# A change to a kernel

A Trainium2 kernel in Tile for eight cores. Each change is traced through the code before it is run; then its result is given, and at the end why.

## The inputs

From the reference program:

~~~python
D_MODEL = 1024
BATCH = 1
SEQ = 512
DEPTH = 1
CONV_DIM = 512
CONV_WIDTH = 31
GLA_HEADS = 4
GLA_DK = 128
GLA_DV = 256
GLA_LOWRANK = 16
GLA_TAU = 16.0
GLA_CHUNK = 64
QK_DIM = GLA_HEADS * GLA_DK
V_DIM = GLA_HEADS * GLA_DV
N_BRANCH = 2
N_GROUPS = 4
EXPERTS_PER_GROUP = 8
N_EXPERTS = N_GROUPS * EXPERTS_PER_GROUP
TOP_K = 2
D_EXPERT = 512
EPS = 1e-6
N_MOD = 6
IN_SIZES = (2 * CONV_DIM, QK_DIM, QK_DIM, V_DIM, V_DIM, GLA_LOWRANK, N_BRANCH * D_MODEL)
IN_DIM = 2 * CONV_DIM + 2 * QK_DIM + 2 * V_DIM + GLA_LOWRANK + N_BRANCH * D_MODEL
kernel_name = "hybrid_conv_gla_hmoe_adaln_block"
_drawn_inputs = setup_float32
def setup_float32(seed: int = 0) -> dict:
    key = jax.random.key(0)
    ks = jax.random.split(key, 32)
    f32 = jnp.float32
    L, D = DEPTH, D_MODEL
    def nrm(k, shape, scale):
        return jax.random.normal(k, shape, f32) * scale
    def gain(k, shape):
        return 1.0 + 0.05 * jax.random.normal(k, shape, f32)
    return {
        "x": jax.random.normal(ks[0], (BATCH, SEQ, D), f32),
        "c": jax.random.normal(ks[1], (BATCH, D), f32),
        "w_ada": nrm(ks[2], (L, D, N_MOD * D), 0.5 * D ** -0.5),
        "b_ada": nrm(ks[3], (L, N_MOD * D), 0.02),
        "g_norm1": gain(ks[4], (L, D)),
        "w_in": nrm(ks[5], (L, D, IN_DIM), D ** -0.5),
        "w_dw": nrm(ks[6], (L, CONV_WIDTH, 1, CONV_DIM), CONV_WIDTH ** -0.5),
        "b_dw": nrm(ks[7], (L, CONV_DIM), 0.02),
        "g_conv_ln": gain(ks[8], (L, CONV_DIM)),
        "b_conv_ln": nrm(ks[9], (L, CONV_DIM), 0.02),
        "w_conv_pw": nrm(ks[10], (L, CONV_DIM, D), CONV_DIM ** -0.5),
        "b_conv_pw": nrm(ks[11], (L, D), 0.02),
        "w_a2": nrm(ks[12], (L, GLA_LOWRANK, QK_DIM), GLA_LOWRANK ** -0.5),
        "b_a2": nrm(ks[13], (L, QK_DIM), 0.02),
        "g_gla_norm": gain(ks[14], (L, V_DIM)),
        "w_gla_o": nrm(ks[15], (L, V_DIM, D), V_DIM ** -0.5),
        "w_out": nrm(ks[16], (L, D, D), D ** -0.5),
        "g_norm2": gain(ks[17], (L, D)),
        "w_router_g": nrm(ks[18], (L, D, N_GROUPS), D ** -0.5),
        "b_router_g": nrm(ks[19], (L, N_GROUPS), 0.01),
        "w_router_e": nrm(ks[20], (L, D, N_EXPERTS), D ** -0.5),
        "b_router_e": nrm(ks[21], (L, N_EXPERTS), 0.01),
        "w1": nrm(ks[22], (L, N_EXPERTS, D, D_EXPERT), D ** -0.5),
        "w3": nrm(ks[23], (L, N_EXPERTS, D, D_EXPERT), D ** -0.5),
        "w2": nrm(ks[24], (L, N_EXPERTS, D_EXPERT, D), D_EXPERT ** -0.5),
        "w_ada_f": nrm(ks[25], (D, 2 * D), 0.5 * D ** -0.5),
        "b_ada_f": nrm(ks[26], (2 * D,), 0.02),
        "g_final": gain(ks[27], (D,)),
    }
def setup_float32(seed=0):
    import zlib
    import numpy as np
    out = dict(_drawn_inputs(seed))
    spreads = {}
    factors = {'b_ada': 3.148,
     'g_norm1': 4.174,
     'b_dw': 8.0,
     'g_conv_ln': 6.823,
     'b_conv_ln': 23.778,
     'b_conv_pw': 23.677,
     'b_a2': 8.0,
     'g_gla_norm': 7.477,
     'g_norm2': 3.353,
     'b_router_g': 8.0,
     'b_router_e': 31.064}
    for name, (base, spread) in spreads.items():
        noise = np.random.default_rng([zlib.crc32(name.encode()), seed]).standard_normal(out[name].shape)
        drawn = base * np.exp(spread * noise) if base else spread * noise
        out[name] = __import__('jax').numpy.asarray(drawn.astype(out[name].dtype))
    for name, factor in factors.items():
        out[name] = (out[name] * factor).astype(out[name].dtype)
    return out
def setup_inputs():
    return {k: jnp.asarray(v).astype(jnp.bfloat16) for k, v in setup_float32(0).items()}
~~~

## The kernel

This version passes the check below. Parts that the changes do not touch are left out, as marked.

~~~python
import numpy as np
import concourse.bass as bass
import concourse.tile as tile
from concourse import mybir
F32, F16, BF = mybir.dt.float32, mybir.dt.float16, mybir.dt.bfloat16
AF = mybir.ActivationFunctionType
OP = mybir.AluOpType
G8 = [list(range(8))]
ALL = ("core_a", "core_b", "hbm")
D, S, CAP = 1024, 512, 64
EPS = 1e-6
def input_shard_spec():
    return {
        "c": (None, ALL),
        "w_ada": (None, ALL, None),
        "w_ada_f": (ALL, None),
        "w_dw": (None, None, None, ALL),
        "b_dw": (None, ALL),
        "g_conv_ln": (None, ALL),
        "b_conv_ln": (None, ALL),
        "w_conv_pw": (None, None, ALL),
        "b_conv_pw": (None, ALL),
# ... lines 23 to 29 left out
    }
def _pack(cols, dt):
    off, parts, o = {}, [], 0
    for k, v in cols.items():
        off[k] = (o, v.shape[1])
        o += v.shape[1]
        parts.append(v)
    return np.concatenate(parts, 1).astype(dt), off
def _consts():
# ... lines 39 to 51 left out
    a = {
# ... lines 53 to 62 left out
        "pos": np.tile((np.arange(64)[:, None] < np.arange(64)[None, :]) * 1.0, (2, 2)),
        "iota": np.tile(np.arange(1, CAP + 1)[None, :], (128, 1)),
# ... lines 65 to 70 left out
class Pin:
    def __init__(self, eng, tc):
        self._e, self._tc = eng, tc
    def __getattr__(self, n):
        f = getattr(self._e, n)
        def g(*a, **k):
            r = f(*a, **k)
            if hasattr(r, "ins"):
                self._tc.keep_in_program_order(r)
            return r
        return g
def kernel(tc: tile.TileContext, ins: dict, outs: list) -> None:
    nc = tc.nc
    V, A, T, P, SP = (Pin(e, tc) for e in (nc.vector, nc.scalar, nc.tensor, nc.gpsimd, nc.sync))
# ... lines 85 to 97 left out
    ):
        def t(shape, dt, name, tag=None, bufs=1):
            return sb.tile(shape, dt, name=name, tag=tag or name, bufs=bufs)
        def tmp(name, p=128, dt=F32):
            return sb.tile([p, 512], dt, name=name, tag="tmp", bufs=8)
        def ps(shape, dt=F32, name="p"):
            return pp.tile(shape, dt, name=name, tag="ps", bufs=8)
        loads = []
        def after(load, what):
            tc.add_manual_dep(load.ins, what.ins.name, mybir.DependencyInfo(mybir.DependencyClass.Sync, mybir.DependencyReason.DATA), reason="order of exchanges and loads")
        def ld(out_, in_, window=4):
            r_ = SP.dma_start(out=out_, in_=in_)
            if window and len(loads) >= window:
                tc.add_manual_dep(r_.ins, loads[-window].ins.name, mybir.DependencyInfo(mybir.DependencyClass.Sync, mybir.DependencyReason.DATA), reason="paced")
            if window:
                loads.append(r_)
            return r_
# ... lines 115 to 119 left out
        yr = [oga[:, 4 * i:4 * i + 4].rearrange("p a (b f) -> p (a b) f", b=2).bitcast(BF) for i in range(2)]
        u2a = t([128, 8, 512], F16, "u2a")
        u2r = u2a[:]
# ... lines 123 to 141 left out
        dm = t([1, 1], F32, "dm")
        def table(func):
            A.activation(out=dm[:], in_=eps[0:1], func=func)
        V.memset(eps[:], EPS)
# ... lines 146 to 151 left out
        w_in = ins["w_in"]
        def win(c0, n):
            return w_in[0, :, bass.ds(c0, n)].rearrange("(k p) f -> p k f", p=128)
        wqk = t([128, 8, 256], BF, "wqk", tag="w2_1")
        wv = t([128, 8, 256], BF, "wv", tag="w3_1")
        wcr = t([128, 2, 8, 128], BF, "wcr")
# ... lines 158 to 168 left out
        P.dma_start(out=vt[8:9, :], in_=ins["g_gla_norm"][:, :])
        P.dma_start(out=vt[9:10, :], in_=ins["b_conv_pw"][:, :])
        for n_, k_ in enumerate(("b_dw", "g_conv_ln", "b_conv_ln")):
            P.dma_start(out=vt[10 + n_:11 + n_, :].rearrange("o (t f) -> o t f", t=2), in_=ins[k_].unsqueeze(1).to_broadcast([1, 2, 64]) if hasattr(ins[k_], "unsqueeze") else ins[k_][:, :].unsqueeze(1).to_broadcast([1, 2, 64]))
        P.dma_start(out=vt[16:32, 0:64], in_=ins["w_dw"][0, 0:31:2, 0, :])
        P.dma_start(out=vt[17:32, 64:128], in_=ins["w_dw"][0, 1:31:2, 0, :])
        cc_cm = tc.collective(replica_groups=G8, shared_outs=[x_[:] for x_ in shared], sems=16)
        cc = cc_cm.__enter__()
        sems = iter(cc.sems)
        def gather(dst, src, pat):
            s = next(sems)
            inc = cc.remote_dma_broadcast_einops(dst, src, remote_sem=s, repeat=pat)
            cc.wait_inc(s, inc, acquire=[dst])
        def a2a(dst, src, pat):
            s = next(sems)
            inc = cc.remote_dma_broadcast_einops(dst, src, remote_sem=s, rearrange=pat)
            cc.wait_inc(s, inc, acquire=[dst])
        wz = ps([128, 512], name="wz")
        def warm(n):
            for _ in range(n):
                T.matmul(wz[:], lhsT=ident, rhs=cA[:, 0:512], start=True, stop=True)
        warm(6)
        th = t([128, 1], F32, "cth")
        A.activation(out=th[:], in_=csb[:], func=AF.Tanh, scale=0.5)
        ch = t([128, 1], F32, "chalf")
        V.tensor_scalar(out=ch[:], in0=csb[:], scalar1=0.5, scalar2=None, op0=OP.mult)
        ca = t([128, 1], F32, "ca")
        V.scalar_tensor_tensor(out=ca[:], in0=th[:], scalar=1.0, in1=ch[:], op0=OP.add, op1=OP.mult)
        ca32 = t([128, 32], F16, "ca32")
        V.tensor_copy(out=ca32[:], in_=ca[:].to_broadcast([128, 32]))
        ARS = AF.Abs_reciprocal_sqrt
        def mod_partial(wt, dst, eng=None):
            pm = ps([128, 512], name="pm")
            for j in range(4):
                last = T.matmul(pm[32 * j:32 * j + 32, :], lhsT=ca32[:], rhs=wt[:, 512 * j:512 * j + 512], start=True, stop=True, tile_position=(0, 32 * j))
            if eng is V:
                V.tensor_copy(out=dst, in_=pm[:])
            else:
                A.copy(out=dst, in_=pm[:])
            return last
# ... lines 209 to 215 left out
        nrm = lambda a, b: A.activation(out=rsx[:, a:b], in_=ssx[:, a:b], func=ARS, scale=1.0 / D, bias=eps[:])
        def norm(i):
            V.tensor_scalar(out=xn[:, i], in0=x_sb[:, i], scalar1=rsx[:, i:i + 1], scalar2=None, op0=OP.mult)
        sq_a(0)
# ... lines 220 to 242 left out
        A.activation(out=xn[:, 1], in_=x_sb[:, 1], func=AF.Copy, scale=rsx[:, 1:2])
# ... lines 244 to 247 left out
        xT = [ps([128, 2, 512], F16, name=f"pt{kk}") for kk in range(4)]
        def transposes(i):
            for k in range(8):
                T.transpose(xT[k // 2][:, k % 2, 128 * i:128 * i + 128], xn[:, i, 128 * k:128 * k + 128], ident)
# ... lines 252 to 255 left out
        A.copy(out=vT[:], in_=pvt[:])
# ... lines 257 to 271 left out
        V.scalar_tensor_tensor(out=A1[:].rearrange("p (j i) -> p j i", j=2), in0=pv[:, 2:4, :], scalar=1.0, in1=g1s.rearrange("p (j i) -> p j i", j=2), op0=OP.add, op1=OP.mult)
        V.tensor_copy(out=sh1[:].rearrange("p (j i) -> p j i", j=2), in_=pv[:, 0:2, :])
# ... lines 274 to 280 left out
        V.tensor_scalar(out=lgh[:, 0:2], in0=vT[:, 11:13], scalar1=0.5, scalar2=None, op0=OP.mult)
        V.tensor_scalar(out=lgh[:, 2:3], in0=vT[:, 11:12], scalar1=-0.5, scalar2=None, op0=OP.mult)
        V.tensor_scalar(out=gh[:], in0=ggl, scalar1=0.5, scalar2=None, op0=OP.mult)
# ... lines 284 to 297 left out
        w2t = [None] * 4
        def ld1(tile_, w, e):
            src = ins[w][0, e].rearrange("(k p) f -> p k f", p=128)
            k_, f_ = src.shape[1:]
            for j in range(k_):
                for c in range(0, f_, 512):
                    ld(tile_[:, j, c:c + 512], src[:, j, c:c + 512], 7)
# ... lines 305 to 318 left out
        for hf in range(2):
# ... lines 320 to 329 left out
        w2t[0] = t([128, 4, 1024], BF, "w2_0b", tag="w2_0")
        ld1(w2t[0], "w2", 0)
        w2t[1] = t([128, 4, 1024], BF, "w2_1b", tag="w2_1")
# ... lines 333 to 341 left out
        w2t[2] = t([128, 4, 1024], BF, "w2_2b", tag="w2_2")
        ld1(w2t[2], "w2", 2)
        w2t[3] = t([128, 4, 1024], BF, "w2_3b", tag="w2_3")
        ld1(w2t[3], "w2", 3)
        expert_loads = loads[-96:]
        def projT(w, c0, name, order=range(8), mid=None):
            p_ = ps([128, 512], name=name)
            for n_, k in enumerate(order):
                T.matmul(p_[:], lhsT=w[:, k, c0:c0 + 128], rhs=uT[:, k], start=(n_ == 0), stop=(n_ == 7))
                if n_ == 3 and mid is not None:
                    mid()
            return p_
        pq = projT(wqk, 0, "pq", (0, 4, 1, 2, 5, 3, 6, 7))
        pa = ps([128, 512], name="pa1")
        for kk in range(2):
            for j in range(4):
                T.matmul(pa[32 * j:32 * j + 32, :], lhsT=wa1p[:, 2 * j + kk, :], rhs=uT[:, 2 * j + kk], start=(kk == 0), stop=(kk == 1), tile_position=(0, 32 * j))
        a1 = t([128, 512], F16, "a1")
        table(AF.Softplus)
        A.activation(out=a1[:], in_=pa[:], func=AF.Identity, bias=kA["e16"])
        pg = ps([128, 4, 128], name="pg")
        ls = t([128, 4, 128], F16, "ls")
        def decay_logits():
            for i in range(4):
                T.matmul(pg[:, i], lhsT=a1[:, 128 * i:128 * i + 128], rhs=wa2f[:], start=True, stop=True)
        pc = projT(wcg, 0, "pc", mid=decay_logits)
        A.activation(out=ls[:], in_=pg[:], func=AF.Softplus, scale=-1.0)
        table(AF.Exp)
        sg = tmp("sg", 64)
        A.activation(out=sg[:], in_=pc[64:128, :], func=AF.Tanh, scale=0.5)
        V.scalar_tensor_tensor(out=zp[0:64, 30:542], in0=sg[:], scalar=1.0, in1=pc[0:64, :], op0=OP.add, op1=OP.mult)
        dg = t([128, 16, 64], F16, "dg")
        P.tensor_tensor(out=dg[:], in0=kA["dident"].unsqueeze(1).to_broadcast([128, 16, 64]), in1=vT[:, 16:32].unsqueeze(2).to_broadcast([128, 16, 64]), op=OP.mult)
        P.tensor_copy(out=zp[64:128, 31:543], in_=zp[0:64, 30:542])
# ... lines 376 to 390 left out
        V.tensor_copy(out=bsm[:], in_=pb[:, :, 63:64])
        c2s = (slice(0, 2), slice(2, 4))
        for c2 in c2s:
            V.tensor_tensor(out=bc[:, c2], in0=pb[:, c2], in1=bsm[:, c2].to_broadcast([128, 2, 128]), op=OP.subtract)
            V.tensor_scalar(out=bc[:, c2], in0=bc[:, c2], scalar1=40.0, scalar2=-40.0, op0=OP.min, op1=OP.max)
        el = tmp("el")[:, 0:384].rearrange("p (c i) -> p c i", c=3)
        A.activation(out=e1[:, 0:2], in_=bc[:, 0:2], func=AF.Exp)
        A.activation(out=e2[:, 0:2], in_=bc[:, 0:2], func=AF.Exp, scale=-1.0)
        A.activation(out=el, in_=prv[:], func=AF.Exp)
        A.activation(out=e1[:, 2:4], in_=bc[:, 2:4], func=AF.Exp)
        A.activation(out=e2[:, 2:4], in_=bc[:, 2:4], func=AF.Exp, scale=-1.0)
        A.activation(out=em[:, 0].unsqueeze(2), in_=bsm[:], func=AF.Exp)
        A.activation(out=em[:, 1].unsqueeze(2), in_=pb[:, :, 127:128], func=AF.Exp)
        pz = ps([128, 256], name="pz")
        for m in range(16):
            for th_ in range(2):
                T.matmul(pz[64 * th_:64 * th_ + 64, :], lhsT=dg[:, m, :], rhs=zp[:, 2 * m + 256 * th_:2 * m + 256 * th_ + 256], start=(m == 0), stop=(m == 15), tile_position=(0, 64 * th_))
        pkt = ps([128, 3, 128], name="pkt")
        for i in range(3):
            for k in range(8):
                T.matmul(pkt[:, i], lhsT=uT[:, k, 128 * i:128 * i + 128], rhs=wqk[:, k, 128:256], start=(k == 0), stop=(k == 7))
        klt = t([128, 3, 128], F16, "klt")
        for c2 in c2s:
            V.scalar_tensor_tensor(out=qe[:, c2], in0=pq3[:, c2], scalar=128 ** -0.5, in1=e1[:, c2], op0=OP.mult, op1=OP.mult)
            V.tensor_tensor(out=ke[:, c2], in0=pk3[:, c2], in1=e2[:, c2], op=OP.mult)
        zc = t([128, 256], F16, "zc")
        A.activation(out=zc[:], in_=pz[:], func=AF.Identity, scale=0.5, bias=bdw)
        zq = t([128, 256], BF, "zq")
        A.activation(out=zq[:], in_=zc[:], func=AF.Square)
        V.tensor_tensor(out=klt[:], in0=pkt[:], in1=el, op=OP.mult)
# ... lines 421 to 424 left out
        V.tensor_tensor(out=aT[:], in0=pat[:], in1=kA["mask"].unsqueeze(1).to_broadcast([128, 4, 128]), op=OP.mult)
        pl = [ps([64, 256], name=f"pl{th_}") for th_ in range(2)]
        for si, zs in enumerate((zc, zq)):
            for th_ in range(2):
                T.matmul(pl[th_][32 * si:32 * si + 32, :], lhsT=kA["mean"][64 * th_:64 * th_ + 64, :], rhs=zs[64 * th_:64 * th_ + 64, :], start=True, stop=True, tile_position=(64 * th_, 32 * si))
        lns = t([64, 512], F16, "lns")
        for th_ in range(2):
# ... lines 432 to 434 left out
        P.tensor_copy(out=idb[:], in_=ident)
        iotaM = t([128, CAP, 32], F16, "iotaM")
        P.tensor_copy(out=iotaM[:], in_=kA["iota"].unsqueeze(2).to_broadcast([128, CAP, 32]))
        v = t([128, 4, 256], F16, "v")
        for i2 in range(2):
# ... lines 440 to 444 left out
        for g in range(3):
            mod_partial(wa2x[:, 2048 * g:2048 * g + 2048] if g < 2 else waf, msr[:, g], A if g == 1 else V)
        gather(modr2[:], msr[0:128:32], "R p g f -> S (R p g) f")
        pst = ps([128, 4, 2], name="pst")
# ... lines 449 to 452 left out
        for i in range(3):
            T.matmul(pu[:, i] if i < 2 else pu2[:], lhsT=klt[:, i], rhs=v[:, i], start=True, stop=True)
        Ss = tmp("Ss")[:].rearrange("p (c i) -> p c i", c=2)
        Ts = [tmp(f"Ts{i}")[:, 0:256] for i in range(3)]
# ... lines 457 to 459 left out
        A.copy(out=st[:], in_=pst[:])
        V.tensor_copy(out=u0, in_=pu[:, 0])
        I32 = mybir.dt.int32
        va, ny, nb = (t([128, 4], F32, n_) for n_ in ("va", "ny", "nb"))
        y8 = t([128, 8], F16, "y8")
        muv, ex2 = st[:, :, 0], st[:, :, 1]
        P.tensor_tensor(out=va[:], in0=muv, in1=muv, op=OP.mult)
        P.tensor_tensor(out=va[:], in0=ex2, in1=va[:], op=OP.subtract)
        P.tensor_scalar(out=va[:], in0=va[:], scalar1=0.0, scalar2=EPS, op0=OP.max, op1=OP.add)
        V.tensor_scalar(out=ny[:].bitcast(I32), in0=va[:].bitcast(I32), scalar1=1, scalar2=None, op0=OP.logical_shift_right)
        V.tensor_scalar(out=ny[:].bitcast(I32), in0=ny[:].bitcast(I32), scalar1=-1, scalar2=0x5F3759DF, op0=OP.mult, op1=OP.add)
        for it in range(2):
            P.tensor_tensor(out=nb[:], in0=ny[:], in1=ny[:], op=OP.mult)
            P.tensor_tensor(out=nb[:], in0=nb[:], in1=va[:], op=OP.mult)
            P.tensor_scalar(out=nb[:], in0=nb[:], scalar1=-0.5, scalar2=1.5, op0=OP.mult, op1=OP.add)
            P.tensor_tensor(out=ny[:] if it < 1 else y8[:, 0:4], in0=ny[:], in1=nb[:], op=OP.mult)
        P.tensor_tensor(out=y8[:, 4:8], in0=muv, in1=y8[:, 0:4], op=OP.mult)
        A.activation(out=Ts[0], in_=pu[:, 0], func=AF.Copy, scale=emm[:, 1:2])
        V.scalar_tensor_tensor(out=Ss[:, 0], in0=u0, scalar=eml[:, 1:2], in1=pu[:, 1], op0=OP.mult, op1=OP.add)
        A.activation(out=Ts[1], in_=Ss[:, 0], func=AF.Copy, scale=emm[:, 2:3])
        V.scalar_tensor_tensor(out=Ss[:, 1], in0=Ss[:, 0], scalar=eml[:, 2:3], in1=pu2[:], op0=OP.mult, op1=OP.add)
        A.activation(out=Ts[2], in_=Ss[:, 1], func=AF.Copy, scale=emm[:, 3:4])
        pr = projT(wr_, 0, "pr")
        ths = tmp("ths")
        A.activation(out=ths[:], in_=pr[:], func=AF.Tanh, scale=0.5)
        sr = tmp("sr")
        V.scalar_tensor_tensor(out=sr[:], in0=ths[:], scalar=1.0, in1=pr[:], op0=OP.add, op1=OP.mult)
        po = [ps([128, 4, 128], name=f"po{h_}") for h_ in range(2)]
        plm = ps([128, 2, 256], name="plm")
        def po_half(h_):
            hs_ = slice(128 * h_, 128 * h_ + 128)
            for i in range(4):
                if h_ == 1 and i == 2:
                    ln_rows()
                T.matmul(po[h_][:, i], lhsT=v[:, i, hs_], rhs=aT[:, i], start=True, stop=(i == 0))
                if i > 0:
                    T.matmul(po[h_][:, i], lhsT=Ts[i - 1][:, hs_], rhs=qe[:, i], start=False, stop=True)
        def ln_rows():
            for si in range(2):
                for i in range(4):
                    th_ = i // 2
                    T.matmul(plm[64 * th_:64 * th_ + 64, si, 128 * (i % 2):128 * (i % 2) + 128], lhsT=ident[0:8, 4 * si + i:4 * si + i + 1].to_broadcast([8, 64]), rhs=yT[:], start=True, stop=True, tile_position=(0, 64 * th_))
        po_half(0)
        warm(1)
# ... lines 504 to 506 left out
        A.copy(out=yT[:], in_=pyT[:])
# ... lines 508 to 511 left out
        A.activation(out=o2[:, 0], in_=po[0].rearrange("p c i -> p (c i)"), func=AF.Square)
        A.activation(out=o2[:, 1], in_=po[1].rearrange("p c i -> p (c i)"), func=AF.Square)
        zn = t([128, 256], F16, "zn")
        zb = t([128, 256], F16, "zb")
        V.scalar_tensor_tensor(out=zn[:], in0=zc[:], scalar=lgh[:, 0:1], in1=plm[:, 0], op0=OP.mult, op1=OP.mult)
        V.scalar_tensor_tensor(out=zn[:], in0=plm[:, 1], scalar=lgh[:, 2:3], in1=zn[:], op0=OP.mult, op1=OP.add)
        V.tensor_scalar(out=zb[:], in0=zn[:], scalar1=lgh[:, 1:2], scalar2=None, op0=OP.add)
        V.tensor_tensor(out=ogf[:], in0=po[0].rearrange("p c i -> p (c i)"), in1=sr[:], op=OP.mult)
        tz = t([128, 256], F16, "tz")
        A.activation(out=tz[:], in_=zn[:], func=AF.Tanh, bias=lgh[:, 1:2])
        table(ARS)
        zz = t([128, 256], F16, "zz")
        V.scalar_tensor_tensor(out=zz[:], in0=tz[:], scalar=1.0, in1=zb[:], op0=OP.add, op1=OP.mult)
        gather(zall, zz[:], "R p f -> S p R f")
        pss = ps([128, 512], name="pss")
# ... lines 527 to 530 left out
        for th_ in range(2):
            cs = slice(256 * th_, 256 * th_ + 256)
            A.activation(out=rsb[:, cs], in_=pss[:, cs], func=ARS, scale=1.0 / 256, bias=eps[:])
            V.scalar_tensor_tensor(out=og[:, th_], in0=ogf[:, cs], scalar=gh[:], in1=rsb[:, cs], op0=OP.mult, op1=OP.mult)
            gather(ogr[th_], og[:, th_], "R p f -> S p R f")
        table(AF.Tanh)
        mhl = t([64, 512], F16, "mhl", tag="a1")
        P.memset(mhl[:], 0.0)
# ... lines 539 to 541 left out
        V.tensor_copy(out=mhl[0:12, :], in_=pvs[0:12, :])
        V.tensor_tensor(out=mhl[32:44, :], in0=pvs[0:12, :], in1=mhl[0:12, :], op=OP.subtract)
        gt = []
        for b in (1, 0):
            pgt = projT(wgt, 128 * b, "pgt")
            tg = tmp(f"tg{b}")
            A.activation(out=tg[:], in_=pgt[:], func=AF.Tanh, scale=0.5)
            g_ = t([128, 512], F16, f"gt{b}")
            V.tensor_scalar(out=g_[:], in0=tg[:], scalar1=0.5, scalar2=0.5, op0=OP.mult, op1=OP.add)
            gt.insert(0, g_)
        vecs = {}
        vnames = ["ga1", "sh2", "sc2", "ga2", "shf", "scf"]
        def mod_vec(n, gain=False):
            vi = vnames.index(n)
            def rows(dst, lhs, rhs):
                for hf in range(2):
                    T.matmul(dst[64 * hf:64 * hf + 64, :], lhsT=lhs(hf), rhs=rhs, start=True, stop=True, tile_position=(0, 64 * hf))
            pm = ps([128, 512], name="pvec")
            rows(pm, lambda hf: kA["selv"][0:64, 2 * vi + hf:2 * vi + hf + 1].to_broadcast([64, 64]), mhl[:])
            vecs[n] = t([128, 512], F32, "v_" + n)
            A.copy(out=vecs[n][:], in_=pm[:])
            if gain:
                q = 16 if n == "sc2" else 18
                pg_ = ps([128, 512], name="pgn")
                rows(pg_, lambda hf: ident[0:20, q + hf:q + hf + 1].to_broadcast([20, 64]), b16[:])
                V.scalar_tensor_tensor(out=vecs[n][:], in0=vecs[n][:], scalar=1.0, in1=pg_[:], op0=OP.add, op1=OP.mult)
        mm1 = tmp("mm1")
        mm2 = tmp("mm2")
# ... lines 570 to 572 left out
        for r in range(8):
            for th_ in range(2):
                T.matmul(pyc[th_][:], lhsT=wpw[64 * th_:64 * th_ + 64, r, :], rhs=zall[64 * th_:64 * th_ + 64, r], start=(r == 0), stop=(r == 7), tile_position=(64 * th_, 0))
        for th_, c2 in enumerate(halves):
            V.scalar_tensor_tensor(out=mm1[:, c2], in0=pyc[th_][:], scalar=bpw, in1=gt[0][:, c2], op0=OP.add, op1=OP.mult)
        warm(2)
        for th_, c2 in enumerate(halves):
            pyg = ps([128, 256], name="pyg")
            for r in range(8):
                T.matmul(pyg[:], lhsT=wgo[:, r, :], rhs=ogr[th_][:, r], start=(r == 0), stop=(r == 7))
            V.tensor_tensor(out=mm2[:, c2], in0=pyg[:], in1=gt[1][:, c2], op=OP.mult)
            V.tensor_tensor(out=mT[:, c2], in0=mm1[:, c2], in1=mm2[:, c2], op=OP.add)
        a2a(mTr[:], mT[:].rearrange("p (s f) -> p s f", s=8), "R p S f -> S p R f")
        table(ARS)
        mod_vec("ga1")
# ... lines 588 to 595 left out
        V.tensor_copy(out=shT[:, 0].rearrange("p (r j) -> p r j", r=2), in_=shv)
        V.tensor_tensor(out=shT[:, 1].rearrange("p (r j) -> p r j", r=2), in0=shv, in1=shT[:, 0].rearrange("p (r j) -> p r j", r=2), op=OP.subtract)
# ... lines 598 to 603 left out
        V.tensor_copy(out=lgc[:], in_=plc[:])
        py = ps([128, 512], name="py")
        for k in range(8):
            for hf in range(2):
                T.matmul(py[64 * hf:64 * hf + 64, :], lhsT=mTr[:, k], rhs=wo[k // 4][:, k % 4, 512 * hf:512 * hf + 512], start=(k == 0), stop=(k == 7), tile_position=(0, 64 * hf))
        h = t([128, 512], F32, "h", tag="junk")
        u2 = t([128, 512], F16, "u2")
        sq2 = t([128, 2], F32, "sq2")
        pr2 = ps([128, 1], name="prr")
        for i, cs in enumerate(halves):
            V.tensor_tensor(out=h[:, cs], in0=py[:, cs], in1=vecs["ga1"][:, cs], op=OP.mult)
            V.tensor_tensor(out=h[:, cs], in0=h[:, cs], in1=xo[:, cs], op=OP.add)
            A.activation(out=junk2[:, cs], in_=h[:, cs], func=AF.Square, accum_out=sq2[:, i:i + 1])
            T.matmul(pr2[:], lhsT=kB["pair"], rhs=sq2[:, i:i + 1], start=(i == 0), stop=(i == 1))
# ... lines 618 to 624 left out
        A.copy(out=u2T[:, 0:2], in_=put[:, 0:2])
        rs2 = t([128, 1], F32, "rs2")
        A.activation(out=rs2[:], in_=pr2[:], func=ARS, scale=1.0 / D, bias=eps[:])
        A.copy(out=u2T[:, 2:4], in_=put[:, 2:4])
        table(AF.Exp)
        V.scalar_tensor_tensor(out=u2[:], in0=hs16[:], scalar=rs2[:], in1=vecs["sh2"][:], op0=OP.mult, op1=OP.add)
        gather(u2r, u2[:], "R p f -> S p R f")
        u2_sent = cc.last_trigger
        pl_ = ps([128, 36], name="plg")
        for n_, k in enumerate((0, 4, 1, 5, 2, 6, 3, 7)):
            for half in range(2):
                T.matmul(pl_[64 * half:64 * half + 64, :], lhsT=u2T[:, k % 4, 64 * (k // 4):64 * (k // 4) + 64], rhs=wr[:, k, :], start=(n_ == 0), stop=(n_ == 7), tile_position=(0, 64 * half))
        lg = t([128, 36], F32, "lg")
        V.scalar_tensor_tensor(out=lg[:], in0=pl_[:], scalar=rs2[:], in1=lgc[:], op0=OP.mult, op1=OP.add)
        gm = t([128, 8], F32, "gm")
        V.tensor_reduce(out=gm[:, 0:1], in_=lg[:, 0:4], axis=mybir.AxisListType.X, op=OP.max)
        bigm = t([128, 4], F32, "bigm")
        V.tensor_scalar(out=bigm[:], in0=lg[:, 0:4], scalar1=gm[:, 0:1], scalar2=-1e30, op0=OP.is_lt, op1=OP.mult)
        lem = t([128, 4, 8], F32, "lem")
        V.tensor_tensor(out=lem[:], in0=lg[:, 4:36].rearrange("p (g e) -> p g e", g=4), in1=bigm[:].unsqueeze(2).to_broadcast([128, 4, 8]), op=OP.add)
        V.tensor_scalar(out=gm[:, 1:2], in0=gm[:, 0:1], scalar1=-1.0, scalar2=None, op0=OP.mult)
        lemf = lem[:].rearrange("p g e -> p (g e)")
        mx = t([128, 8], F32, "mx")
        V.max(out=mx[:], in_=lemf)
        eg = t([128, 4], F32, "eg")
        A.activation(out=eg[:], in_=lg[:, 0:4], func=AF.Exp, bias=gm[:, 1:2], accum_out=gm[:, 2:3])
        nv = t([128, 1], F32, "nv")
        V.tensor_scalar(out=nv[:], in0=mx[:, 0:1], scalar1=-1.0, scalar2=None, op0=OP.mult)
        ee = t([128, 32], F32, "ee")
        A.activation(out=ee[:], in_=lemf, func=AF.Exp, bias=nv[:])
        den = t([128, 3], F32, "den")
        em2 = t([128, 32], F32, "em2")
        V.scalar_tensor_tensor(out=em2[:], in0=lemf, scalar=mx[:, 1:2], in1=ee[:], op0=OP.is_ge, op1=OP.mult, accum_out=den[:, 0:1])
        V.tensor_tensor(out=den[:, 1:2], in0=den[:, 0:1], in1=gm[:, 2:3], op=OP.mult)
        V.reciprocal(out=den[:, 2:3], in_=den[:, 1:2])
        comb = t([128, 32], F32, "comb")
        V.tensor_scalar(out=comb[:], in0=em2[:], scalar1=den[:, 2:3], scalar2=None, op0=OP.mult)
        a2a(cbr[:], comb[:].rearrange("p (s e) -> p s e", s=8), "R p S e -> S p R e")
        after(expert_loads[41], u2_sent)
        after(expert_loads[42], cc.last_trigger)
        g2s = t([128, 2, 2, 256], F16, "g2s")
        for hf in range(2):
            pg2 = ps([128, 2, 256], name="pg2")
            c_ = 2 * vnames.index("ga2") + hf
            T.matmul(pg2.rearrange("p a b -> p (a b)"), lhsT=kA["selv"][0:64, c_:c_ + 1].to_broadcast([64, 128]), rhs=mhl[:], start=True, stop=True)
            A.copy(out=g2s[:, :, hf], in_=pg2[:])
        mod_vec("shf")
        mod_vec("scf", True)
        hh = t([128, 2, 512], BF, "hh", tag="qe")
        P.tensor_copy(out=hh[:, 0], in_=h[:])
        P.tensor_tensor(out=hh[:, 1], in0=h[:], in1=hh[:, 0], op=OP.subtract)
        warm(9)
        cbf = cbr[:].rearrange("p r e -> p (r e)")
        mk = t([128, 32], F16, "mk")
        V.tensor_scalar(out=mk[:], in0=cbf, scalar1=0.0, scalar2=None, op0=OP.is_gt)
        ppos = ps([128, 32], name="ppos")
        T.matmul(ppos[:], lhsT=kA["pos"][0:64, :], rhs=mk[0:64, :], start=True, stop=False)
        for r in range(1, 8):
            T.matmul(ppos[:, 4 * r:32], lhsT=ones[0:64, :], rhs=mk[0:64, 0:32 - 4 * r], start=False, stop=(r == 7))
        posm = t([128, 32], F16, "posm")
        V.scalar_tensor_tensor(out=posm[:], in0=ppos[:], scalar=1.0, in1=mk[:], op0=OP.add, op1=OP.mult)
        Pm = t([128, CAP, 32], F16, "Pm", tag="uT")
        warm(4)
        for rg in (slice(0, 16), slice(16, 32)):
            V.tensor_tensor(out=Pm[:, :, rg], in0=iotaM[:, :, rg], in1=posm[:, rg].unsqueeze(1).to_broadcast([128, CAP, 16]), op=OP.is_equal)
        c16r = t([128, 32], F16, "c16r")
        V.tensor_copy(out=c16r[:], in_=cbf)
        Pw = t([128, 32, CAP], F16, "Pw", tag="iotaM")
        Pr = Pm[:].rearrange("p s (r e) -> p r e s", r=8)
        pcn = ps([1, 32], name="pcn")
        T.matmul(pcn[:], lhsT=ones[0:64, 0:1], rhs=mk[0:64, :], start=True, stop=True)
        cn4 = t([1, 4], F32, "cn4")
        cni = t([1, 1], mybir.dt.int32, "cni")
        V.tensor_reduce(out=cn4[:], in_=pcn[:].rearrange("p (r e) -> p e r", r=8), axis=mybir.AxisListType.X, op=OP.add)
        V.tensor_reduce(out=cni[:], in_=cn4[:], axis=mybir.AxisListType.X, op=OP.max)
        P.tensor_tensor(out=Pw[:], in0=Pm[:].rearrange("p s c -> p c s"), in1=c16r[:].unsqueeze(2).to_broadcast([128, 32, CAP]), op=OP.mult)
        Pwr = Pw[:].rearrange("p (r q j) s -> p r q (j s)", r=8, q=2)
        xg = t([128, 8, 256], F16, "xg", tag="wcr")
        for q in range(4):
            px = [ps([128, 256], name=f"px{hf}") for hf in range(2)]
            for r in range(8):
                for hf in range(2):
                    T.matmul(px[hf][:], lhsT=u2r[64 * hf:64 * hf + 64, r, 128 * q:128 * q + 128], rhs=Pr[64 * hf:64 * hf + 64, r], start=(r == 0), stop=(r == 7), tile_position=(64 * hf, 0))
            V.tensor_copy(out=xg[:, q], in_=px[0][:])
            A.copy(out=xg[:, 4 + q], in_=px[1][:])
        hid = t([128, 4, 4, 64], F16, "hid", tag="v")
        ye = t([128, 2, 2, 2, 256], BF, "ye")
        PT = t([128, 2, 8, 64], F16, "PT", tag="dg")
        def up(e):
            ph = ps([128, 2, 4, 64], name="ph")
            for a_, wt in ((0, w1t[e]), (1, w3t[e])):
                for f in range(4):
                    for k in range(8):
                        T.matmul(ph[:, a_, f], lhsT=wt[:, k, 128 * f:128 * f + 128], rhs=xg[:, k, 64 * e:64 * e + 64], start=(k == 0), stop=(k == 7))
            tt = tmp("tt")[:, 0:256].rearrange("p (f s) -> p f s", f=4)
            sl = tmp("sl")[:, 0:256].rearrange("p (f s) -> p f s", f=4)
            A.activation(out=tt, in_=ph[:, 0], func=AF.Tanh, scale=0.5)
            V.scalar_tensor_tensor(out=sl, in0=tt, scalar=1.0, in1=ph[:, 0], op0=OP.add, op1=OP.mult)
            V.scalar_tensor_tensor(out=hid[:, e], in0=sl, scalar=0.5, in1=ph[:, 1], op0=OP.mult, op1=OP.mult)
        def overflow():
            with tc.If(most > CAP):
                with tc.For_i(CAP, most, CAP):
                    V.tensor_scalar(out=posm[:], in0=posm[:], scalar1=float(-CAP), scalar2=None, op0=OP.add)
                    posr = posm[:].rearrange("p (r e) -> p r e", r=8)
                    cr = c16r[:].rearrange("p (r e) -> p r e", r=8)
                    for e in range(4):
                        oh = tmp("oh", dt=F16)[:].rearrange("p (r s) -> p r s", r=8)
                        ow = tmp("ow", dt=F16)[:].rearrange("p (r s) -> p r s", r=8)
                        V.tensor_tensor(out=oh, in0=kA["iota"].unsqueeze(1).to_broadcast([128, 8, CAP]), in1=posr[:, :, e:e + 1].to_broadcast([128, 8, CAP]), op=OP.is_equal)
                        V.tensor_tensor(out=ow, in0=oh, in1=cr[:, :, e:e + 1].to_broadcast([128, 8, CAP]), op=OP.mult)
                        xs = tmp("xs", 64)[:].bitcast(F16).rearrange("p (h f) -> p h f", h=2)
                        for hf in range(2):
                            pxo = ps([64, 512], name="pxo")
                            for r in range(8):
                                T.matmul(pxo[:], lhsT=oh[64 * hf:64 * hf + 64, r], rhs=u2r[64 * hf:64 * hf + 64, r], start=(r == 0), stop=(r == 7), tile_position=(64 * hf, 0))
                            V.tensor_copy(out=xs[:, hf], in_=pxo[:])
                        pxt = ps([128, 8, 64], F16, name="pxt")
                        for k in range(8):
                            T.transpose(pxt[:, k], xs[:, k // 4, 128 * (k % 4):128 * (k % 4) + 128], ident[0:64, 0:64])
                        xe = tmp("xe", dt=F16)[:].rearrange("p (k s) -> p k s", k=8)
                        V.tensor_copy(out=xe, in_=pxt[:])
                        pho = [ps([64, 512], name=f"pho{i}") for i in range(2)]
                        for i, wt in enumerate((w1t[e], w3t[e])):
                            for k in range(8):
                                T.matmul(pho[i][:], lhsT=xe[:, k], rhs=wt[:, k, :], start=(k == 0), stop=(k == 7))
                        tt, sl = tmp("tto", 64), tmp("slo", 64)
                        A.activation(out=tt[:], in_=pho[0][:], func=AF.Tanh, scale=0.5)
                        V.scalar_tensor_tensor(out=sl[:], in0=tt[:], scalar=1.0, in1=pho[0][:], op0=OP.add, op1=OP.mult)
                        hs_ = tmp("hso", 64, F16)
                        V.scalar_tensor_tensor(out=hs_[:], in0=sl[:], scalar=0.5, in1=pho[1][:], op0=OP.mult, op1=OP.mult)
                        pht = ps([128, 4, 64], F16, name="pht")
                        for f in range(4):
                            T.transpose(pht[:, f], hs_[:, 128 * f:128 * f + 128], ident[0:64, 0:64])
                        hT = tmp("hTo", dt=F16)[:, 0:256].rearrange("p (f s) -> p f s", f=4)
                        V.tensor_copy(out=hT, in_=pht[:])
                        yo = tmp("yo", 64)[:].bitcast(BF)
                        for hf in range(2):
                            pyo = ps([64, 512], name="pyo")
                            for f in range(4):
                                T.matmul(pyo[:], lhsT=hT[:, f], rhs=w2t[e][:, f, 512 * hf:512 * hf + 512], start=(f == 0), stop=(f == 3))
                            V.tensor_tensor(out=yo[:, 512 * hf:512 * hf + 512].rearrange("p (c x) -> p c x", c=2), in0=pyo[:].rearrange("p (c x) -> p c x", c=2), in1=g2s[0:64, :, hf], op=OP.mult)
                        pwt = ps([64, 8, 64], F16, name="pwt")
                        for r in range(8):
                            T.transpose(pwt[:, r], ow[0:64, r], ident[0:64, 0:64])
                        wT = tmp("wTo", 64, F16)[:].rearrange("p (r s) -> p r s", r=8)
                        V.tensor_copy(out=wT, in_=pwt[:])
                        for r in range(8):
                            pso = ps([128, 2, 256], name="pso")
                            for hf in range(2):
                                T.matmul(pso[64 * hf:64 * hf + 64].rearrange("p a b -> p (a b)"), lhsT=wT[:, r], rhs=yo[:, 512 * hf:512 * hf + 512], start=True, stop=True, tile_position=(0, 64 * hf))
                            V.tensor_tensor(out=ypt[:, :, r], in0=ypt[:, :, r], in1=pso[:], op=OP.add)
        def down(q):
            for c2 in range(2):
                pe_ = ps([128, 2, 256], name="pye")
                for f in range(4):
                    for j in range(2):
                        e = 2 * q + j
                        w_ = w2t[e][:, f].rearrange("p (h c x) -> p c h x", h=2, c=2)[:, c2]
                        T.matmul(pe_[64 * j:64 * j + 64], lhsT=hid[:, e, f], rhs=w_, start=(f == 0), stop=(f == 3), tile_position=(0, 64 * j))
                V.tensor_tensor(out=ye[:, q, c2], in0=pe_[:], in1=g2s[:, c2], op=OP.mult)
        up(0)
        most = nc.values_load(cni[:], min_val=0, max_val=512)
        up(1)
        up(2)
        ppt = [ps([128, 2, 4, 64], F16, name=f"ppt{i}") for i in range(2)]
        for q in range(2):
            for r in range(8):
                p0 = 64 * (r % 2)
                T.transpose(ppt[r % 2][:, q, r // 2], Pwr[p0:p0 + 64, r, q], ident[p0:p0 + 64, p0:p0 + 64], tile_position=(p0, 0))
        for i in range(2):
            (V.tensor_copy, A.copy)[i](out=PT[:, :, i::2], in_=ppt[i][:])
        up(3)
        down(0)
        down(1)
        h2 = t([128, 512], F32, "h2", tag="ke")
        ypt = t([128, 2, 8, 256], BF, "ypt", tag="uT")
        for c2 in range(2):
            yp = ypt[:, c2]
            for s2 in range(4):
                py_ = ps([128, 2, 256], name="pys")
                for s in range(2):
                    for q in range(2):
                        for hf in range(2):
                            T.matmul(py_[64 * hf:64 * hf + 64, s], lhsT=PT[:, q, 2 * s2 + s], rhs=ye[:, q, c2, hf], start=(q == 0), stop=(q == 1), tile_position=(0, 64 * hf))
                if s2 % 2 == 0:
                    V.tensor_copy(out=yp[:, 2 * s2:2 * s2 + 2], in_=py_[:])
                else:
                    A.copy(out=yp[:, 2 * s2:2 * s2 + 2], in_=py_[:])
        overflow()
        for c2 in range(2):
            a2a(yr[c2], ypt[:, c2], "R p S f -> S p R f")
        table(ARS)
        sqf = t([128, 2], F32, "sqf")
        table(ARS)
        warm(8)
        prf = ps([128, 1], name="prf")
        for c2 in range(2):
            cs = slice(256 * c2, 256 * c2 + 256)
            pyt = ps([128, 256], name="pyt")
            for i in range(2):
                T.matmul(pyt[:], lhsT=idb[:], rhs=hh[:, i, cs], start=(i == 0), stop=False)
            for r in range(8):
                T.matmul(pyt[:], lhsT=idb[:], rhs=yr[c2][:, r], start=False, stop=(r == 7))
            A.activation(out=junk2[:, cs], in_=pyt[:], func=AF.Square, accum_out=sqf[:, c2:c2 + 1])
            V.tensor_tensor(out=h2[:, cs], in0=pyt[:], in1=vecs["scf"][:, cs], op=OP.mult)
        for c2 in range(2):
            T.matmul(prf[:], lhsT=kB["pair"], rhs=sqf[:, c2:c2 + 1], start=(c2 == 0), stop=(c2 == 1))
        rsf = t([128, 1], F32, "rsf")
        A.activation(out=rsf[:], in_=prf[:], func=ARS, scale=1.0 / D, bias=eps[:])
        for c2 in range(2):
            cs = slice(256 * c2, 256 * c2 + 256)
            fin = t([128, 256], BF, "fin", bufs=2)
            V.scalar_tensor_tensor(out=fin[:], in0=h2[:, cs], scalar=rsf[:], in1=vecs["shf"][:, cs], op0=OP.mult, op1=OP.add)
            gather(fr[c2], fin[:], "R p f -> S p R f")
            for hf in range(2):
                eng = (SP, A)[hf]
                eng.dma_start(out=out[0].rearrange("(r p) f -> p r f", p=64)[:, :, 512 * hf + 256 * c2:512 * hf + 256 * c2 + 256], in_=fr[c2][64 * hf:64 * hf + 64])
        cc_cm.__exit__(None, None, None)
~~~

## The check

Each version is built for the chip and then run in the instruction-level simulator with its race detector on. The run must end, and the outputs must be finite and agree with the reference within bounds. A version can fail by a data race, a semaphore race, a deadlock, NaN or inf, wrong values, a read of memory that it has not written, or a refusal by the build. The simulator fills memory that was never written with NaN and refuses most reads of bytes that still belong to an earlier tile. Tile gives a tile its slot at its first write; tiles of one tag take their slots in the order in which the code first writes them, while other ready work may be reordered; a deadlock over slots is found when the kernel is built.

## Change 1, to the kernel above

~~~diff
--- before.py
+++ after.py
@@ -656,12 +656,12 @@
         em2 = t([128, 32], F32, "em2")
         V.scalar_tensor_tensor(out=em2[:], in0=lemf, scalar=mx[:, 1:2], in1=ee[:], op0=OP.is_ge, op1=OP.mult, accum_out=den[:, 0:1])
         V.tensor_tensor(out=den[:, 1:2], in0=den[:, 0:1], in1=gm[:, 2:3], op=OP.mult)
-        V.reciprocal(out=den[:, 2:3], in_=den[:, 1:2])
+        recip = V.reciprocal(out=den[:, 2:3], in_=den[:, 1:2])
         comb = t([128, 32], F32, "comb")
         V.tensor_scalar(out=comb[:], in0=em2[:], scalar1=den[:, 2:3], scalar2=None, op0=OP.mult)
         a2a(cbr[:], comb[:].rearrange("p (s e) -> p s e", s=8), "R p S e -> S p R e")
-        after(expert_loads[41], u2_sent)
-        after(expert_loads[42], cc.last_trigger)
+        after(expert_loads[46], u2_sent)
+        after(expert_loads[47], recip)
         g2s = t([128, 2, 2, 256], F16, "g2s")
         for hf in range(2):
             pg2 = ps([128, 2, 256], name="pg2")
@@ -723,6 +723,7 @@
             V.scalar_tensor_tensor(out=hid[:, e], in0=sl, scalar=0.5, in1=ph[:, 1], op0=OP.mult, op1=OP.mult)
         def overflow():
             with tc.If(most > CAP):
+                V.memset(ypx[:], 0.0)
                 with tc.For_i(CAP, most, CAP):
                     V.tensor_scalar(out=posm[:], in0=posm[:], scalar1=float(-CAP), scalar2=None, op0=OP.add)
                     posr = posm[:].rearrange("p (r e) -> p r e", r=8)
@@ -772,7 +773,8 @@
                             pso = ps([128, 2, 256], name="pso")
                             for hf in range(2):
                                 T.matmul(pso[64 * hf:64 * hf + 64].rearrange("p a b -> p (a b)"), lhsT=wT[:, r], rhs=yo[:, 512 * hf:512 * hf + 512], start=True, stop=True, tile_position=(0, 64 * hf))
-                            V.tensor_tensor(out=ypt[:, :, r], in0=ypt[:, :, r], in1=pso[:], op=OP.add)
+                            V.tensor_tensor(out=ypt[:, 0, r], in0=ypt[:, 0, r], in1=pso[:, 0], op=OP.add)
+                            V.tensor_tensor(out=ypx[:, r], in0=ypx[:, r], in1=pso[:, 1], op=OP.add)
         def down(q):
             for c2 in range(2):
                 pe_ = ps([128, 2, 256], name="pye")
@@ -798,6 +800,8 @@
         down(1)
         h2 = t([128, 512], F32, "h2", tag="ke")
         ypt = t([128, 2, 8, 256], BF, "ypt", tag="uT")
+        ypx = t([128, 8, 256], BF, "ypx", tag="wcr")
+        P.memset(ypx[:, 0, 0:1], 0.0)
         for c2 in range(2):
             yp = ypt[:, c2]
             for s2 in range(4):
@@ -810,9 +814,12 @@
                     V.tensor_copy(out=yp[:, 2 * s2:2 * s2 + 2], in_=py_[:])
                 else:
                     A.copy(out=yp[:, 2 * s2:2 * s2 + 2], in_=py_[:])
-        overflow()
-        for c2 in range(2):
-            a2a(yr[c2], ypt[:, c2], "R p S f -> S p R f")
+            if c2 == 0:
+                overflow()
+            else:
+                with tc.If(most > CAP):
+                    V.tensor_tensor(out=yp, in0=yp, in1=ypx[:], op=OP.add)
+            a2a(yr[c2], yp, "R p S f -> S p R f")
         table(ARS)
         sqf = t([128, 2], F32, "sqf")
         table(ARS)
~~~

### Trace

**Step 1. The diff, hunk by hunk.**
- `recip = V.reciprocal(...)` names an existing instruction. The load gates move from `expert_loads[41]`/`[42]` to `[46]`/`[47]`, and the second now waits on `recip` instead of `cc.last_trigger`.
- `V.memset(ypx[:], 0.0)` is added inside `tc.If(most > CAP)`, ahead of the loop.
- The add of `pso` splits in two: `[:, 0]` goes to `ypt[:, 0, r]` and `[:, 1]` to `ypx[:, r]`.
- `ypx`, [128, 8, 256] BF on tag "wcr", is added with a one-column GpSimd memset.
- `overflow()` moves after the c2 = 0 scatter. A second `tc.If` adds `ypx` into `yp` at c2 = 1. Each `a2a` is now sent inside the c2 loop.

**Step 2. Gate indices.** `expert_loads = loads[-96:]`. One `ld1` of a w1 or w3 expert makes 8 × 1 = 8 loads, and one of w2 makes 4 × 2 = 8. Twelve tensors give 96, so 46 and 47 are valid, and are the last two loads of the sixth tensor. The tensor order is partly in omitted lines.

**Step 3. Does the new gate close a cycle?** Load 46 waits for `u2_sent`, and load 47 for `recip`. The window of 7 makes load 47 wait also for load 40, and 53 for 46. Everything on SP behind load 47 is held until `recip`. `recip` needs `den`, which needs `em2`, `ee`, `mx`, `lg`, and finally `pl_` and `rs2`. None of the printed producers reads an expert weight: those tiles are first read by `up(0)`, after `recip` on the pinned queues. The held loads themselves wait on older readers of their slots, which do not wait on expert loads. Loads 41 to 45 are merely freed sooner. Their tile slots are still guarded by the readers of the earlier tiles. The chain runs one way.

**Step 4. Is `recip` a usable dependency object?** `Pin.__getattr__` returns `r`, and `after` takes `what.ins.name`. `V.reciprocal` is an engine instruction, so its completion can be signalled to SP as a `Sync` edge. Replacing the comb trigger by an earlier point orders no data: the load destination is a weight tile, while the comb send reads `comb` and writes `cbr`.

**Step 5. The slot of `ypx`.** Its size is 8 × 256 × 2 = 4096 bytes per partition. `wcr` is 2 × 8 × 128 × 2 = 4096 bytes, and `xg` is 8 × 256 × 2 = 4096 bytes. The tag has one slot, so there is no growth. The order of first writes is `wcr`, `xg`, then `ypx` at `P.memset(ypx[:, 0, 0:1], 0.0)`. The last read of `xg` is `rhs=xg[:, k, 64 * e:64 * e + 64]` in `up(3)`, ahead of `down(0)`. Does `overflow` still read `xg`? It gathers into `xs` from `u2r`, transposes to `xe`, and never names `xg`. The memset waits for `up(3)`'s matmuls, which depend on nothing behind that memset. Slot reuse neither loops nor overlaps.

**Step 6. Who writes `ypx` before it is read?** The GpSimd memset covers only column 0 of r = 0. In the taken branch, `V.memset(ypx[:], 0.0)` writes all 2048 elements per partition before the loop. Trip 1, e = 0, r = 0 reads zero and writes the first sum; r = 7 does the last; e = 3 repeats over the sums. Another `For_i` trip accumulates without clearing, because the memset lies outside the loop. In the untaken branch the rest stays unwritten, but the only later read is under the same `most > CAP`. `most` is loaded once and not changed. Both conditions agree, so the unwritten bytes are never read.

**Step 7. State of `ypt` during overflow.** At c2 = 0, s2 = 0..3 write rows 0 to 7 of `ypt[:, 0]`, so the read-modify-write of `ypt[:, 0, r]` finds data. `ypt[:, 1]` is unwritten then, and the split keeps the loop off it. At c2 = 1 four copies fill rows 0 to 7 of `ypt[:, 1]`, then `out=yp, in0=yp, in1=ypx[:]` adds [128, 8, 256] to the same shape. Every expert's contribution to both halves appears once. The extra half's sum is rounded in bf16 apart from the base, a difference of the size of the former per-expert rounding.

**Step 8. Operands.** `pso[:, 0]` and `pso[:, 1]` are [128, 256] slices of one PSUM tile of 2048 bytes, one bank. Each VectorE add has one PSUM input, and the Trainium skill's PSUM page allows at most one. Both adds run on VectorE after the two matmuls, with Tile ordering the bank. The final add has two SBUF inputs starting at partition 0, the same quadrant. The GpSimd memset writes SBUF only.

**Step 9. Other values used by the moved overflow.** c2 = 1 afterwards needs `PT` and `ye`; overflow writes neither. It alters `posm`, whose users have all gone before. Its `ps` and `tmp` tiles are taken between the c2 = 0 and c2 = 1 `pys` tiles, and no PSUM tile from c2 = 0 is read after its copy.

**Step 10. The earlier send.** `a2a(yr[0], yp, ...)` comes after overflow and reads `ypt[:, 0]`. Do later writes touch what it reads? The c2 = 1 copies and conditional add write `ypt[:, 1]`, 4096 bytes further along the partition. `yr[0]` is in `oga`, whose `ogr` readers feed `mT` and hence every later exchange, so each core has finished them before any peer gets this far. Two semaphores are still taken, in the same order.

**Step 11. The second If with a send outstanding.** Can its wait hang? Each core sends its c2 = 0 part before its own second If, whichever branch it takes, so a wait for `yr[0]` needs no peer to pass that If. The block has one VectorE add and no `For_i`, hence no semaphore reset while the transfer is in flight. The loop with its resets ends before the first `yr` send, and the expert loads were consumed by `up(3)` and `down(1)`. The c2 = 1 send follows the If and reads `ypt[:, 1]`, so Tile orders it behind the add.

**Step 12. Weighing.** No fault follows from the printed lines. The riskiest new access is the read of `ypx` in the second If; it is closed by `V.memset(ypx[:], 0.0)` under the identical condition. A residual doubt is the conditional block beside an outstanding exchange. The forecast is that the version passes.

Verdict before the run: it passes the check (chance of passing: 85 in 100).

### Result

The version deadlocked.

~~~text
concourse.bass_interp.DeadlockException: Deadlock detected!
Tile pxo_1572 (needed by I-1552, BassTileConditionalBlock from kernel.py::725) is waiting for a slot of tag 'ps' of pool 'ps' (bufs=8); only 1 of that tag's slots is held (by wz_152), but this control-flow block can't start until as many are free as its body uses.
If the tiles on a line above must be live at the same time, raise bufs= for their tag or give some of them another tag.
Core 0, ins I-2091, InstRemoteDMABroadcastHostgenTriggerAnt from kernel.py::184 deadlocked waiting for instruction I-2069, InstTensorTensor from kernel.py::77 to complete in instruction I-2091
Core 0, ins I-2091, InstRemoteDMABroadcastHostgenTriggerAnt from kernel.py::184 deadlocked waiting for instruction I-2074, InstTensorTensor from kernel.py::77 to complete in instruction I-2091
Core 0, ins I-2092, InstRemoteWaitInc from kernel.py::185 deadlocked waiting for instruction I-2091, InstR
~~~

## Trying a fix

The message says that the block from `kernel.py::725`, the `tc.If` of `overflow()`, needs every slot of tag 'ps': one of 8 is held, by `wz_152`, and that is too many. `wz` lives until its last writer, `warm(8)`. Before the change no tensor instruction of the outer code stood between `overflow()` and `warm(8)`, so the warm matmuls could likely run ahead of the block and free `wz`. The moved `overflow()` puts the `pys` tiles of c2 = 1 between them. These take 'ps' slots after the block's tiles, and the pinned `warm(8)` follows their matmuls. So the block waits for `wz`, `wz` for `warm(8)`, and `warm(8)` for the block. I-2091, an `a2a` trigger, waits behind I-2069 and I-2074, likely adds in the block; the last line is cut. The old `wz` must end before the block; a fresh tile for `warm(8)` does that and leaves the matmuls in place.

~~~diff
--- before.py
+++ after.py
@@ -824,4 +824,5 @@
         sqf = t([128, 2], F32, "sqf")
         table(ARS)
+        wz = ps([128, 512], name="wz")
         warm(8)
         prf = ps([128, 1], name="prf")
~~~

`warm` looks up `wz` when called, so the old tile ends with `warm(4)`, ahead of `overflow()`, and all 8 slots can become free. The new tile is first written after the c2 = 1 `pys` tiles and released after `warm(8)`; it adds one turn of tag 'ps' and no space. The second `tc.If` takes no 'ps' tile. The remaining risk is a fault hidden so far in that block or in the earlier send, which the printed lines do not show. Chance of passing: 84 in 100.

The patched version passed the check.

The run confirms that ending the first `wz` early cures the deadlock; nothing ran on a chip. The change stays whole; `warm(8)` can no longer run ahead of the block. "The old `wz` must end before the block" is too strong: a body using fewer slots would also do. That `warm(8)` once ran early is inferred.

## Why change 1 failed

The rule that decides the case comes from the message: a conditional block starts only when as many slots of a tag are free as its body uses. That tiles of one tag are first written in code order comes from the check's text. Before the change the block took the same 'ps' tiles and `wz` had the same later writer. What likely protected it was that no new 'ps' tile and no pinned matmul stood between the block and that writer.

On a chip. The build stops while the instructions are being ordered, so no program exists and nothing reaches a chip.

The trace in hindsight. Step 9 stopped short: "Its `ps` and `tmp` tiles are taken between the c2 = 0 and c2 = 1 `pys` tiles, and no PSUM tile from c2 = 0 is read after its copy." It recorded the new placement but looked only at the `pys` tiles, counted no slots, and never asked whether another 'ps' tile was alive. `wz = ps([128, 512], name="wz")` and the later `warm(8)` show one that is. The 17 allocations per expert show a body that can fill the tag. Following `T`'s pinned order from the c2 = 1 matmuls to `warm(8)` would have raised the suspicion before the run, given the check's warning about slot deadlocks. That a block waits for all of its slots at once is stated only by the message.

Step 11 asked whether the second If could hang, but weighed peers and semaphores, not slots around the first If. Step 12's doubt about a block beside an outstanding exchange pointed at the wrong thing, and its "No fault follows from the printed lines" claimed too much: `wz`, `warm(8)`, the body's tiles and the moved block are all printed, though the rule that joins them is not. The patched version keeps the moved block and both sends, and passes. The counts in steps 2 and 5 stand.

To carry over. When a conditional block is added or moved, count the slots of each tag that its body uses and list the tiles of that tag, such as a warm-up tile, that are first written before the block and still written or read after it. Then check whether program order, or the order in which later tiles of the tag take their slots, keeps those later uses behind the block.
